# A change to a kernel

A Trainium2 kernel in Tile. Each change is traced through the code before it is run; then its result is given, and at the end why.

## The inputs

From the reference program:

~~~python
D_MODEL = 1024
BATCH = 1
SEQ = 1024
DEPTH = 1
PLE_DIM = 256
MIX_WIDTH = D_MODEL
POOL_WIDTH = MIX_WIDTH // 2
POOL_WINDOWS = (2, 4, 8, 16)
N_POOL_GROUPS = len(POOL_WINDOWS)
POOL_GROUP = POOL_WIDTH // N_POOL_GROUPS
HEAD_DIM = 64
ATTN_WIDTH = MIX_WIDTH - POOL_WIDTH
N_Q_HEADS = ATTN_WIDTH // HEAD_DIM
N_KV_HEADS = 2
GQA_GROUP = N_Q_HEADS // N_KV_HEADS
KV_WIDTH = N_KV_HEADS * HEAD_DIM
IN_WIDTH = POOL_WIDTH + ATTN_WIDTH + 2 * KV_WIDTH
WINDOW = 128
BLOCK = 128
D_FF = 4 * D_MODEL
LN_EPS = 1e-5
DEEPNORM_ALPHA = (2 * DEPTH) ** 0.25
DEEPNORM_BETA = (8 * DEPTH) ** -0.25
NEG_INF = -1e30
kernel_name = "hymba_pool_swa_deepnorm_layer"
_drawn_inputs = setup_inputs
def setup_inputs(seed: int = 0) -> dict:
    key = jax.random.key(seed)
    ks = jax.random.split(key, 16)
    f32 = jnp.float32
    def nrm(k, shape, std):
        return jax.random.normal(k, shape, f32) * std
    return {
        "x": nrm(ks[0], (BATCH, SEQ, D_MODEL), 1.0),
        "p": nrm(ks[1], (DEPTH, BATCH, SEQ, PLE_DIM), 1.0),
        "w_in": nrm(ks[2], (DEPTH, D_MODEL, IN_WIDTH), D_MODEL ** -0.5),
        "w_pool": nrm(ks[3], (DEPTH, N_POOL_GROUPS, POOL_GROUP, POOL_GROUP), POOL_GROUP ** -0.5),
        "pool_scale": 1.0 + nrm(ks[4], (DEPTH, POOL_WIDTH), 0.1),
        "attn_sinks": nrm(ks[5], (DEPTH, N_Q_HEADS), 0.5),
        "w_out": nrm(ks[6], (DEPTH, MIX_WIDTH, D_MODEL), MIX_WIDTH ** -0.5 * DEEPNORM_BETA),
        "ln1_g": 1.0 + nrm(ks[7], (DEPTH, D_MODEL), 0.05),
        "ln1_b": nrm(ks[8], (DEPTH, D_MODEL), 0.02),
        "w_ff1": nrm(ks[9], (DEPTH, D_MODEL, D_FF), D_MODEL ** -0.5),
        "w_ff2": nrm(ks[10], (DEPTH, D_FF, D_MODEL), D_FF ** -0.5 * DEEPNORM_BETA),
        "ln2_g": 1.0 + nrm(ks[11], (DEPTH, D_MODEL), 0.05),
        "ln2_b": nrm(ks[12], (DEPTH, D_MODEL), 0.02),
        "w_ple": nrm(ks[13], (DEPTH, PLE_DIM, D_MODEL), PLE_DIM ** -0.5),
        "w_ple_gate": nrm(ks[14], (DEPTH, D_MODEL, D_MODEL), D_MODEL ** -0.5),
        "b_ple_gate": nrm(ks[15], (DEPTH, D_MODEL), 0.02),
    }
def setup_inputs(seed=0):
    import zlib
    import numpy as np
    out = dict(_drawn_inputs(seed))
    spreads = {}
    factors = {'attn_sinks': 8.0, 'ln1_b': 3.163, 'ln2_b': 3.22, 'b_ple_gate': 8.0}
    for name, (base, spread) in spreads.items():
        noise = np.random.default_rng([zlib.crc32(name.encode()), seed]).standard_normal(out[name].shape)
        drawn = base * np.exp(spread * noise) if base else spread * noise
        out[name] = __import__('jax').numpy.asarray(drawn.astype(out[name].dtype))
    for name, factor in factors.items():
        out[name] = (out[name] * factor).astype(out[name].dtype)
    return out
~~~

## The kernel

This version passes the check below.

~~~python
import concourse.bass as bass
import concourse.tile as tile
from concourse import mybir
from concourse.masks import make_identity
from concourse._compat import with_exitstack
from contextlib import ExitStack
F32 = mybir.dt.float32
F32R = mybir.dt.float32r
AF = mybir.ActivationFunctionType
ALU = mybir.AluOpType
P = 128
D = 1024
S = 1024
HALF = 512
NT = S // P
NK = D // P
DFF = 4096
NPAIR = DFF // P // 2
NQUAD = NPAIR // 2
NH = 8
HD = 64
LN_EPS = 1e-5
ALPHA = 2.0 ** 0.25
WINDOWS = (2, 4, 8, 16)
PAD = 16
SLOPES = [2.0 ** -(h + 1) for h in range(NH)]
FIRST = ((2, 0, 1), (0, 0, 2), (1, 0, 2), (2, 1, 2), (0, 2, 4), (2, 2, 4), (1, 2, 4), (0, 4, 8), (2, 4, 6), (1, 4, 8), (2, 6, 8))
PRODUCTS = {
    1: (((0, 0, 1), (1, 1, 1)), ((0, 0, 1), (1, 1, 1)), ((0, 0, 1), (1, 1, 1))),
    2: (((1, 0, 1), (1, 1, 1)), ((0, 0, 1),), ((1, 0, 1), (1, 1, -1))),
    3: (((0, 0, 1),), ((0, 1, 1), (1, 1, -1)), ((0, 1, 1),)),
    4: (((1, 1, 1),), ((1, 0, 1), (0, 0, -1)), ((1, 0, 1),)),
    5: (((0, 0, 1), (0, 1, 1)), ((1, 1, 1),), ((0, 0, -1), (0, 1, 1))),
    6: (((1, 0, 1), (0, 0, -1)), ((0, 0, 1), (0, 1, 1)), ((1, 1, 1),)),
    7: (((0, 1, 1), (1, 1, -1)), ((1, 0, 1), (1, 1, 1)), ((0, 0, 1),)),
}
SEQUENCE = (1, 5, 4, 3, 7, 6, 2)
MERGE = {7: 4, 6: 3}
QORDER = (6, 7, 0, 1, 2, 3, 4, 5)
NKEEP = 2
STEPS = {
    "a11": ("11", "A", False),
    "s2": ("T2", "B", False),
    "s3": ("T3", "Y", False),
    "s1": ("T1", "Z", False),
    "a12": ("21", "A", True),
    "s4": ("22", "Z", True),
    "a22": ("T4", "Y", True),
}
BLOCK = {"a11": 0, "a12": 1, "a21": 2, "a22": 3}
NPRE = 8
AHEAD = 4
@with_exitstack
def layer(ctx, tc, xT, x, pT, w_in, w_pool, pscale, sinks, w_out, ln1, w1, w2, ln2, w_ple, w_gate, bgate, bias, rcount, out):
    nc = tc.nc
    PSUM = bass.MemoryType.PSUM
    cp = ctx.enter_context(tc.tile_pool(name="cp", bufs=1))
    sb = ctx.enter_context(tc.tile_pool(name="sb", bufs=1))
    uid = [0]
    def nm(s):
        uid[0] += 1
        return f"{s}_{uid[0]}"
    def big(shape, dt=F32R):
        return sb.tile(shape, dt, tag="c", bufs=6, name=nm("c"))
    def wt(shape, dt=F32R):
        return sb.tile(shape, dt, tag="w", bufs=2, name=nm("w"))
    def nat(shape, dt=F32):
        return sb.tile(shape, dt, tag="n", bufs=8, name=nm("n"))
    def stage(shape):
        return sb.tile(shape, F32, tag="st", bufs=2, name=nm("st"))
    def small(shape):
        return sb.tile(shape, F32, tag="sm", bufs=10, name=nm("sm"))
    def high(dst, src, scale=None):
        if scale is None:
            nc.scalar.copy(out=dst, in_=src)
        else:
            nc.scalar.mul(out=dst, in_=src, mul=scale)
    def low(eng, dst, src, hi):
        eng.tensor_tensor(out=dst, in0=src, in1=hi.bitcast(F32), op=ALU.subtract)
    def load_split(dst_h, dst_l, src, shape, eng, st=None):
        st = stage(shape) if st is None else st
        nc.sync.dma_start(out=st, in_=src)
        high(dst_h, st)
        low(eng, dst_l, st, dst_h)
    def mm3(o, ah, al, bh, bl, first, last, more=False):
        nc.tensor.matmul(o, ah, bh, start=first, stop=False, skip_group_check=more)
        nc.tensor.matmul(o, ah, bl, start=False, stop=False, skip_group_check=more)
        nc.tensor.matmul(o, al, bh, start=False, stop=last, skip_group_check=more)
    def add(o, a, b, op=ALU.add):
        nc.vector.tensor_tensor(out=o, in0=a, in1=b, op=op)
    ident = cp.tile([P, P], F32, name="ident")
    make_identity(nc, ident)
    mhalf = cp.tile([P, 1], F32, name="mhalf")
    nc.vector.memset(mhalf, -0.5)
    h_dram = [tc.dram_tile([P, D], F32, name=f"hd{n}") for n in range(NT)]
    f_dram = [tc.dram_tile([P, 2, 2, 2, HALF], F32, name=f"fd{q}") for q in range(NQUAD - NKEEP)]
    pa_ctx = ExitStack()
    pa = pa_ctx.enter_context(tc.tile_pool(name="pa", bufs=1))
    ps_ctx = ExitStack()
    ps = ps_ctx.enter_context(tc.tile_pool(name="ps", bufs=1, space=PSUM))
    def keep(shape, dt=F32R):
        return pa.tile(shape, dt, tag="k", bufs=3, name=nm("k"))
    def tmp(shape, dt=F32):
        return pa.tile(shape, dt, tag="tmp", bufs=1, name=nm("tmp"))
    def row(shape, dt=F32):
        return pa.tile(shape, dt, tag="h", bufs=6, name=nm("h"))
    def acc_ps():
        return ps.tile([P, HALF], F32, tag="mm", bufs=4, name=nm("mm"))
    def tr_ps():
        return ps.tile([P, 4, P], F32, tag="pt", bufs=2, name=nm("pt"))
    xs = [[big([P, 2, 4, HALF]) for _ in range(2)] for _ in range(2)]
    def load_x(t):
        for kp in range(4):
            d = xs[t][kp // 2][:, :, (kp % 2) * 2 : (kp % 2) * 2 + 2, :]
            load_split(d[:, 0], d[:, 1], xT[t, kp], None, nc.vector, nat([P, 2, HALF]))
    def z_mm(o, w, t, k):
        xk = xs[t][k // 4]
        mm3(o, w[:, 0, k, :], w[:, 1, k, :], xk[:, 0, k % 4, :], xk[:, 1, k % 4, :], k == 0, k == NK - 1)
    def z_tile(c, t):
        w = wt([P, 2, NK, P])
        load_split(w[:, 0], w[:, 1], w_in[c], [P, NK, P], nc.vector)
        o = acc_ps()
        for k in range(NK):
            z_mm(o, w, t, k)
        return o
    def z_first():
        w = [wt([P, 2, NK, P]) for _ in range(2)]
        raw = [stage([P, NK, P]) for _ in range(2)]
        xr = [nat([P, 2, HALF]) for _ in range(4)]
        def w_part(c, a, b):
            load_split(w[c][:, 0, a:b], w[c][:, 1, a:b], w_in[c, :, a:b], None, nc.vector, raw[c][:, a:b])
        def x_part(a, b):
            d = xs[0][a // 4][:, :, a % 4 : a % 4 + b - a, :]
            load_split(d[:, 0], d[:, 1], xT[0, a // 2, :, a % 2 : a % 2 + b - a, :], None, nc.vector, xr[a // 2][:, a % 2 : a % 2 + b - a])
        for c, a, b in FIRST:
            if c < 2:
                w_part(c, a, b)
            else:
                x_part(a, b)
        os = [acc_ps() for _ in range(2)]
        for k in range(NK):
            for c in range(2):
                z_mm(os[c], w[c], 0, k)
        return os
    KH = [None] * 2
    def keys(t, o):
        KH[t] = keep([P, 2, 2, HALF])
        for g in range(2):
            r = slice(g * HD, (g + 1) * HD)
            high(KH[t][0:HD, 0, g, :], o[r, :])
            high(KH[t][HD:P, 0, g, :], o[r, :])
            low(nc.vector, KH[t][0:HD, 1, g, :], o[r, :], KH[t][0:HD, 0, g, :])
            low(nc.vector, KH[t][HD:P, 1, g, :], o[r, :], KH[t][HD:P, 0, g, :])
    VV = [None]
    def values(t, o):
        if t == 0:
            VV[0] = keep([P, NT, 2, 2, HD])
        vt = row([P, HALF])
        nc.scalar.copy(out=vt, in_=o)
        pv = tr_ps()
        for b in range(4):
            nc.tensor.transpose(pv[:, b, :], vt[:, b * P : (b + 1) * P], ident)
        v4 = pv.rearrange("p b (g d) -> p b g d", g=2)
        dst = VV[0][:, 4 * t : 4 * t + 4]
        for g in range(2):
            high(dst[:, :, g, 0, :], v4[:, :, g, :])
            low(nc.vector, dst[:, :, g, 1, :], v4[:, :, g, :], dst[:, :, g, 0, :])
    QQ = [[None] * 4 for _ in range(2)]
    def queries(t, half):
        for j in (2 * half, 2 * half + 1):
            o = z_tile(2 + j, t)
            q = nat([P, 2, HALF], F32R)
            QQ[t][j] = q
            for i in range(2):
                r = slice(i * HD, (i + 1) * HD)
                sc = HD ** -0.5 / SLOPES[2 * j + i]
                high(q[0:HD, i, :], o[r, :], sc)
                nc.vector.scalar_tensor_tensor(
                    out=q[HD:P, i, :], in0=o[r, :], scalar=sc, in1=q[0:HD, i, :].bitcast(F32),
                    op0=ALU.mult, op1=ALU.subtract,
                )
    mixA = [None] * 2
    def attention(n):
        t, c = n // 4, (n % 4) * P
        yt = pa.tile([P, 4, P], F32, tag="y", bufs=2, name=nm("y"))
        lo = 0 if n else 1
        k0 = lo * P
        for g in range(2):
            e = pa.tile([P, 4, 2 * P + 1], F32, tag="e", bufs=2, name=nm("e"))
            st = small([P, 16])
            for j in range(2):
                s = ps.tile([P, 2, 2 * P], F32, tag="s", bufs=1, name=nm("s"))
                for i in range(2):
                    ql = QQ[t][2 * g + j][:, i, c : c + P]
                    if n % 4:
                        parts = [(slice(0, 2 * P), KH[t], c - P, 2 * P)]
                    elif n:
                        parts = [(slice(0, P), KH[t - 1], HALF - P, P), (slice(P, 2 * P), KH[t], c, P)]
                    else:
                        parts = [(slice(P, 2 * P), KH[t], c, P)]
                    for dst, kt, kk, kn in parts:
                        nc.tensor.matmul(s[:, i, dst], ql, kt[:, 0, g, kk : kk + kn], start=True, stop=False)
                        nc.tensor.matmul(s[:, i, dst], ql, kt[:, 1, g, kk : kk + kn], start=False, stop=True)
                for i in range(2):
                    h = 4 * g + 2 * j + i
                    nc.vector.tensor_tensor_reduce(
                        out=e[:, 2 * j + i, k0 : 2 * P], in0=s[:, i, k0 : 2 * P], in1=nd[:, k0 : 2 * P],
                        scale=SLOPES[h], scalar=sink_sb[:, h : h + 1], op0=ALU.add, op1=ALU.max,
                        accum_out=st[:, 2 * j + i : 2 * j + i + 1],
                    )
            nc.gpsimd.tensor_copy(out=e[:, :, 2 * P], in_=sink_sb[:, 4 * g : 4 * g + 4])
            nc.vector.tensor_scalar(out=st[:, 4:8], in0=st[:, 0:4], scalar1=-1.0, scalar2=None, op0=ALU.mult)
            for i in range(4):
                nc.scalar.activation(
                    out=e[:, i, k0 : 2 * P + 1], in_=e[:, i, k0 : 2 * P + 1], func=AF.Exp,
                    bias=st[:, 4 + i : 5 + i], scale=1.0, accum_out=st[:, 8 + i : 9 + i],
                )
            nc.vector.reciprocal(out=st[:, 12:16], in_=st[:, 8:12])
            for i in range(4):
                nc.vector.tensor_scalar(
                    out=e[:, i, k0 : 2 * P], in0=e[:, i, k0 : 2 * P], scalar1=st[:, 12 + i : 13 + i], scalar2=None, op0=ALU.mult
                )
            av = ps.tile([P, HALF], F32, tag="av", bufs=1, name=nm("av"))
            for kb in range(lo, 2):
                pt = tr_ps()
                for i in range(4):
                    nc.tensor.transpose(pt[:, i, :], e[:, i, kb * P : (kb + 1) * P], ident)
                pp = pa.tile([P, 2, 4, P], F32R, tag="pp", bufs=2, name=nm("pp"))
                high(pp[:, 0], pt)
                low(nc.vector, pp[:, 1], pt, pp[:, 0])
                blk = n - 1 + kb
                nc.tensor.matmul(av, VV[0][:, blk, g], pp[:, 0], start=(kb == lo), stop=False)
                nc.tensor.matmul(av, VV[0][:, blk, g], pp[:, 1], start=False, stop=(kb == 1))
            yl = pa.tile([P, HALF], F32, tag="yl", bufs=1, name=nm("yl"))
            nc.scalar.copy(out=yl[0:HD], in_=av[HD:P, :])
            nc.vector.tensor_tensor(
                out=yt[g * HD : (g + 1) * HD].rearrange("p a b -> p (a b)"), in0=av[0:HD, :], in1=yl[0:HD], op=ALU.add
            )
        if n % 4 == 0:
            mixA[t] = big([P, 2, 4, HALF])
        m = mixA[t]
        high(m[:, 0, :, c : c + P], yt)
        low(nc.gpsimd, m[:, 1, :, c : c + P], yt, m[:, 0, :, c : c + P])
    mixP = [None] * 2
    wp = pa.tile([P, 2, 4, P], F32R, name="wp")
    halo = pa.tile([P, 4, PAD], F32, name="halo")
    nc.gpsimd.memset(halo, 0.0)
    steps = [(gi, t) for t in range(2) for gi in (3, 2, 1, 0)]
    ahead = []
    def pooling(n):
        for _ in range(n):
            while steps and len(ahead) < 2:
                gi, t = steps.pop(0)
                ahead.append((gi, t, z_tile(6 + gi, t)))
            pool_group(*ahead.pop(0))
    def pool_group(gi, t, o):
        win = WINDOWS[gi]
        u = row([P, PAD + HALF])
        nc.gpsimd.tensor_copy(out=u[:, 0:PAD], in_=halo[:, gi, :])
        nc.scalar.copy(out=u[:, PAD:], in_=o)
        if t == 0:
            nc.gpsimd.tensor_copy(out=halo[:, gi, :], in_=u[:, HALF : HALF + PAD])
        sums = [row([P, PAD + HALF]) for _ in range(2)]
        cur, a, side = 1, u, 0
        while cur < win:
            d0 = 2 * cur - 1
            b = sums[side]
            nc.gpsimd.tensor_tensor(out=b[:, d0:], in0=a[:, d0:], in1=a[:, d0 - cur : PAD + HALF - cur], op=ALU.add)
            a, side, cur = b, 1 - side, 2 * cur
        dd = sums[side][:, PAD:]
        nc.vector.scalar_tensor_tensor(
            out=dd, in0=a[:, PAD:], scalar=1.0 / win, in1=u[:, PAD:], op0=ALU.mult, op1=ALU.subtract
        )
        if t == 0:
            f = win - 1
            nc.gpsimd.tensor_tensor(out=dd[:, 0:f], in0=a[:, PAD : PAD + f], in1=rc[:, 0:f], op=ALU.mult)
            nc.gpsimd.tensor_tensor(out=dd[:, 0:f], in0=dd[:, 0:f], in1=u[:, PAD : PAD + f], op=ALU.subtract)
        dT = tmp([P, 2, HALF], F32R)
        high(dT[:, 0], dd)
        low(nc.gpsimd, dT[:, 1], dd, dT[:, 0])
        y = acc_ps()
        mm3(y, wp[:, 0, gi, :], wp[:, 1, gi, :], dT[:, 0], dT[:, 1], True, True)
        if mixP[t] is None:
            mixP[t] = big([P, 2, 4, HALF])
        m = mixP[t]
        high(m[:, 0, gi, :], y, psc[:, gi : gi + 1])
        nc.vector.scalar_tensor_tensor(
            out=m[:, 1, gi, :], in0=y, scalar=psc[:, gi : gi + 1], in1=m[:, 0, gi, :].bitcast(F32),
            op0=ALU.mult, op1=ALU.subtract,
        )
    first = z_first()
    keys(0, first[0])
    sink_sb = pa.tile([P, NH], F32, name="sink_sb")
    nc.sync.dma_start(out=sink_sb, in_=sinks.partition_broadcast(P))
    psc = pa.tile([P, 4], F32, name="psc")
    nc.sync.dma_start(out=psc, in_=pscale)
    rc = pa.tile([P, PAD], F32, name="rc")
    nc.sync.dma_start(out=rc, in_=rcount.partition_broadcast(P))
    nd = pa.tile([P, 2 * P], F32, name="nd")
    nc.sync.dma_start(out=nd, in_=bias)
    values(0, first[1])
    hn = [None] * NT
    def layer_norm(y, gb, plus):
        st = small([P, 2, 6])
        for i in range(2):
            nc.vector.bn_stats(out=st[:, i, :], in_=y[:, i * HALF : (i + 1) * HALF])
        mv = small([P, 8])
        nc.vector.bn_aggr(out=mv[:, 0:2], in_=st.rearrange("p a b -> p (a b)"))
        v, r0, e, r, m = (mv[:, i : i + 1] for i in range(2, 7))
        nc.vector.tensor_scalar(out=v, in0=mv[:, 1:2], scalar1=LN_EPS, scalar2=None, op0=ALU.add)
        nc.gpsimd.tensor_tensor(out=r0, in0=v, in1=mhalf, op=ALU.pow)
        nc.vector.scalar_tensor_tensor(out=e, in0=r0, scalar=v, in1=r0, op0=ALU.mult, op1=ALU.mult)
        nc.vector.tensor_scalar(out=e, in0=e, scalar1=-0.5, scalar2=1.5, op0=ALU.mult, op1=ALU.add)
        nc.vector.tensor_tensor(out=r, in0=r0, in1=e, op=ALU.mult)
        nc.vector.tensor_scalar(out=m, in0=mv[:, 0:1], scalar1=-1.0, scalar2=None, op0=ALU.mult)
        nc.scalar.activation(out=y, in_=y, func=AF.Identity, bias=m, scale=1.0)
        nc.vector.scalar_tensor_tensor(out=y, in0=y, scalar=r, in1=gb[0], op0=ALU.mult, op1=ALU.mult)
        for i in range(2):
            cs = slice(i * HALF, (i + 1) * HALF)
            plus[i].tensor_tensor(out=y[:, cs], in0=y[:, cs], in1=gb[1][:, cs], op=ALU.add)
    def transposed(y, j, pt):
        for k in range(4):
            kt = 4 * j + k
            nc.tensor.transpose(pt[:, k, :], y[:, kt * P : (kt + 1) * P], ident)
        return pt
    def out_load(dst, dh, kk, st):
        load_split(dst[:, 0], dst[:, 1], w_out[dh, kk], None, nc.gpsimd, st)
    def out_mm(o, n, k, w):
        m = (mixP if k < 4 else mixA)[n // 4]
        c = (n % 4) * P
        mm3(o, m[:, 0, k % 4, c : c + P], m[:, 1, k % 4, c : c + P], w[:, 0, k % 2, :], w[:, 1, k % 2, :], k == 0, k == NK - 1)
    def residual(n, dh, o):
        v = hn[n][:, dh * HALF : (dh + 1) * HALF]
        nc.vector.scalar_tensor_tensor(out=v, in0=v, scalar=ALPHA, in1=o, op0=ALU.mult, op1=ALU.add)
    def out_left(t, staging):
        blocks = range(4 * t, 4 * t + 4)
        for n in blocks:
            hn[n] = nat([P, D])
            nc.sync.dma_start(out=hn[n], in_=x[n * P : (n + 1) * P, :])
        os = [acc_ps() for _ in blocks]
        for k in range(NK):
            if k % 2 == 0:
                w = wt([P, 2, 2, HALF])
                out_load(w, 0, k // 2, staging())
            for n in blocks:
                out_mm(os[n % 4], n, k, w)
        for n in blocks:
            residual(n, 0, os[n % 4])
    wo = []
    def out_right(n):
        o = acc_ps()
        for k in range(NK):
            out_mm(o, n, k, wo[k // 4][:, k // 2 % 2])
        residual(n, 1, o)
    queries(0, 0)
    load_x(1)
    queries(0, 1)
    for n in range(4):
        attention(n)
    queries(1, 0)
    load_split(wp[:, 0], wp[:, 1], w_pool, [P, 4, P], nc.gpsimd)
    pooling(1)
    keys(1, z_tile(0, 1))
    pooling(2)
    queries(1, 1)
    values(1, z_tile(1, 1))
    attention(4)
    pooling(1)
    attention(5)
    pooling(1)
    attention(6)
    pooling(3)
    attention(7)
    pa_ctx.close()
    p1 = ctx.enter_context(tc.tile_pool(name="p1", bufs=1, reuse_waits="tile"))
    def temp(shape=(P, HALF)):
        return p1.tile(list(shape), F32, tag="t", bufs=6, name=nm("t"))
    def part(shape=(P, 2, 4, P), dt=F32R):
        return p1.tile(list(shape), dt, tag="ws", bufs=6, name=nm("ws"))
    def wide(tag, shape, dt):
        return p1.tile(shape, dt, tag=tag, bufs=1, name=nm(tag))
    X = {}
    raw = [None] * 4
    def split_to(name, c, src, eng):
        cs = slice(c * P, (c + 1) * P)
        dh = X[name][:, 0, :, cs]
        high(dh, src)
        low(eng, X[name][:, 1, :, cs], src, dh)
    def tr_av():
        return ps.tile([P, 4, P], F32, tag="av", bufs=1, name=nm("av"))
    def norm1(n):
        t, c = n // 4, n % 4
        layer_norm(hn[n], gb1, (nc.gpsimd, nc.gpsimd))
        a = transposed(hn[n], 0, tr_ps())
        b = transposed(hn[n], 1, tr_av())
        if t == 0:
            raw[c] = nat([P, 2, 4, P])
            nc.scalar.copy(out=raw[c][:, 0], in_=a)
            split_to("11", c, a, nc.vector)
            nc.scalar.copy(out=raw[c][:, 1], in_=b)
            split_to("21", c, b, nc.vector)
        else:
            r12, t1, t2 = (temp((P, 4, P)) for _ in range(3))
            nc.scalar.copy(out=r12, in_=a)
            add(t1, a, raw[c][:, 0], ALU.subtract)
            add(t2, b, t1, ALU.subtract)
            split_to("22", c, b, nc.vector)
            add(r12, b, r12, ALU.subtract)
            split_to("T1", c, t1, nc.gpsimd)
            split_to("T2", c, t2, nc.gpsimd)
            split_to("T3", c, r12, nc.vector)
            nc.gpsimd.tensor_tensor(out=t2, in0=raw[c][:, 1], in1=t2, op=ALU.subtract)
            split_to("T4", c, t2, nc.gpsimd)
        nc.scalar.mul(out=hn[n], in_=hn[n], mul=ALPHA)
        nc.gpsimd.dma_start(out=h_dram[n], in_=hn[n])
    def w_split(src):
        s = part()
        high(s[:, 0], src)
        low(nc.vector, s[:, 1], src, s[:, 0])
        return s
    def prod(o, s, name, more=False):
        xb = X[name]
        for k in range(4):
            mm3(o, s[:, 0, k, :], s[:, 1, k, :], xb[:, 0, k, :], xb[:, 1, k, :], k == 0 and not more, k == 3, more)
    def relu2(dst, src):
        nc.scalar.activation(out=dst, in_=src, func=AF.Relu)
        nc.scalar.activation(out=dst, in_=dst, func=AF.Square)
    def early(p):
        r = wt([P, 2, 4, P], F32)
        nc.sync.dma_start(out=r, in_=w1[p, :, 0:2])
        s = [w_split(r[:, i]) for i in range(2)]
        o = acc_ps()
        prod(o, s[0], "11")
        nc.scalar.copy(out=pre[:, p], in_=o)
        def rest():
            prod(o, s[1], "21", True)
            v = temp()
            relu2(v, o)
            nc.gpsimd.dma_start(out=f_dram[p // 2][:, 0, 0, p % 2], in_=v)
        return rest
    out_left(0, lambda: stage([P, 2, HALF]))
    for j in range(2):
        w = big([P, 2, 2, 2, HALF])
        for i in range(2):
            out_load(w[:, i], 1, 2 * j + i, stage([P, 2, HALF]))
        wo.append(w)
    gb1 = [stage([P, D]) for _ in range(2)]
    for j in range(2):
        nc.sync.dma_start(out=gb1[j], in_=ln1[j].partition_broadcast(P))
    for n in range(4):
        out_right(n)
    X["11"], X["21"] = (big([P, 2, 4, HALF]) for _ in range(2))
    for n in range(4):
        norm1(n)
    out_left(1, lambda: part((P, 2, HALF), F32))
    for n in range(4, NT):
        out_right(n)
    pre = wide("pre", [P, NPRE, HALF], F32)
    X["22"] = wide("x7", [P, 2, 4, HALF], F32R)
    for name in ("T1", "T2", "T3", "T4"):
        X[name] = big([P, 2, 4, HALF])
    rest = early(0)
    for p in range(1, NPRE + 1):
        if p % 2 and p // 2 < 4:
            norm1(4 + p // 2)
        after = early(p) if p < NPRE else None
        rest()
        rest = after
    ps_ctx.close()
    pf = ctx.enter_context(tc.tile_pool(name="pf", bufs=1, space=PSUM, reuse_waits="tile"))
    def bank(shape=(P, HALF)):
        return pf.tile(list(shape), F32, tag="f", bufs=8, name=nm("f"))
    raws, sums = {}, {}
    def source(p, name):
        if p not in raws:
            raws[p] = wt([P, 4, 4, P], F32)
            nc.sync.dma_start(out=raws[p], in_=w1[p])
        r = raws[p]
        if name in BLOCK:
            return r[:, BLOCK[name]]
        if name == "s2":
            sums[p] = stage([P, 2, 4, P])
            add(sums[p][:, 0], r[:, 2], r[:, 3])
            add(sums[p][:, 1], sums[p][:, 0], r[:, 0], ALU.subtract)
        elif name == "s3":
            add(r[:, 2], r[:, 0], r[:, 2], ALU.subtract)
            return r[:, 2]
        elif name == "s4":
            add(sums[p][:, 1], r[:, 1], sums[p][:, 1], ALU.subtract)
        return sums[p][:, 0 if name == "s1" else 1]
    FF = {}
    def hidden_block(p, m, n, make):
        key = (p // 2, m, n)
        if key not in FF:
            FF[key] = nat([P, 2, HALF])
        dst = FF[key][:, p % 2, :]
        make(dst)
        if p % 2 and p // 2 < NQUAD - NKEEP:
            nc.gpsimd.dma_start(out=f_dram[p // 2][:, m, n], in_=FF[key])
    B, U = {}, {}
    def square_sum(u, o):
        def make(dst):
            add(dst, u, o)
            relu2(dst, dst)
        return make
    def square_sum_v(u, o):
        def make(dst):
            add(dst, u, o)
            nc.vector.scalar_tensor_tensor(out=dst, in0=dst, scalar=0.0, in1=dst, op0=ALU.max, op1=ALU.mult)
        return make
    def finish(p, name):
        if name == "a11":
            U[p, 1] = temp()
            nc.scalar.copy(out=U[p, 1], in_=B[p, "A"])
        elif name == "s2":
            U[p, 2] = temp()
            add(U[p, 2], pre[:, p] if p < NPRE else U[p, 1], B[p, "B"])
        elif name == "s3":
            U[p, 3] = temp()
            add(U[p, 3], U[p, 2], B[p, "Y"])
        elif name == "s1":
            hidden_block(p, 1, 1, square_sum(U[p, 3], B[p, "Z"]))
        elif name == "a12":
            hidden_block(p, 0, 0, lambda dst: relu2(dst, B[p, "A"]))
        elif name == "a22":
            hidden_block(p, 1, 0, square_sum(U[p, 2], B[p, "Y"]))
        else:
            hidden_block(p, 0, 1, square_sum_v(U[p, 2], B[p, "Z"]))
    order = []
    for p in range(NPAIR - 2):
        order += [(p, name) for name in STEPS if p >= NPRE or name not in ("a11", "a12")]
    for name in STEPS:
        order += [(p, name) for p in (NPAIR - 2, NPAIR - 1)]
    ready = {}
    for i in range(len(order) + AHEAD):
        if i < len(order):
            ready[i] = w_split(source(*order[i]))
        if i < AHEAD:
            continue
        p, name = order[i - AHEAD]
        xb, where, more = STEPS[name]
        if not more:
            B[p, where] = bank()
        prod(B[p, where], ready.pop(i - AHEAD), xb, more)
        finish(p, name)
    def incoming(shape=(P, 2, HALF)):
        return part(shape, F32)
    hidden = {}
    def hid(q, t, k):
        return hidden[q][:, k, t] if q in hidden else FF[q, k, t]
    SIGN = {1: ALU.add, -1: ALU.subtract}
    units = [(i, q) for i in SEQUENCE for q in QORDER]
    blocks, operands = {}, {}
    right = wide("x7", [P, 2, 2, 2, HALF], F32R)
    def fetch(u):
        i, q = units[u]
        tb = PRODUCTS[i][1]
        first = incoming()
        nc.sync.dma_start(out=first, in_=w2[q, tb[0][0], tb[0][1]])
        blocks[u] = [first]
        if len(tb) == 2:
            src = w2[q, tb[1][0], tb[1][1]]
            if tb[1][2] == 1:
                nc.gpsimd.dma_start(out=first, in_=src, accum_op=ALU.add)
            else:
                second = incoming()
                nc.sync.dma_start(out=second, in_=src)
                blocks[u].append(second)
    def split2(s, src):
        high(s[:, 0], src)
        low(nc.vector, s[:, 1], src, s[:, 0])
        return s
    def prepare(u):
        i, q = units[u]
        ta = PRODUCTS[i][0]
        a = hid(q, *ta[0][:2])
        if len(ta) == 2:
            sa = stage([P, 2, HALF])
            eng = nc.gpsimd if i in (6, 2) else nc.vector
            eng.tensor_tensor(out=sa, in0=a, in1=hid(q, *ta[1][:2]), op=SIGN[ta[1][2]])
            a = sa
        b = blocks[u]
        if len(b) == 2:
            add(b[0], b[0], b[1], ALU.subtract)
        operands[u] = split2(wt([P, 2, 2, HALF]), a), split2(right[:, u % 2], b[0])
    def multiply(u, banks):
        i, q = units[u]
        a, b = operands.pop(u)
        first, last, more = q == QORDER[0], q == QORDER[-1], i in MERGE
        for r in range(2):
            for c in range(4):
                cs = slice(c * P, (c + 1) * P)
                mm3(banks[c], a[:, 0, r, cs], a[:, 1, r, cs], b[:, 0, r, :], b[:, 1, r, :], first and r == 0 and not more, last and r == 1, more)
    acc = []
    def gather(i, c, bk):
        copies = {}
        for t, dh, sign in PRODUCTS[i][2]:
            n, cs = 4 * t + c, slice(dh * HALF, (dh + 1) * HALF)
            if i in (7, 6, 2):
                add(acc[n][:, cs], acc[n][:, cs], bk, SIGN[sign])
                continue
            if sign not in copies:
                copies[sign] = temp()
                high(copies[sign], bk, None if sign == 1 else -1.0)
            nc.gpsimd.dma_start(out=h_dram[n][:, cs], in_=copies[sign], accum_op=ALU.add)
    gates = {}
    def gate_load(j):
        if j == 0:
            gates["b"] = nat([P, D])
            nc.sync.dma_start(out=gates["b"], in_=bgate.partition_broadcast(P))
        w = gates[j] = big([P, 2, 2, D])
        src = w_gate[2 * j * P :] if j < 4 else (w_ple, pT)[j - 4]
        for k in range(2):
            load_split(w[:, 0, k], w[:, 1, k], src[k * P : (k + 1) * P, :], None, nc.vector, incoming((P, D)))
    def gate_in(n):
        h2 = wt([P, 2, NK, P])
        for j in range(2):
            pt = transposed(acc[n], j, bank((P, 4, P)))
            dh = h2[:, 0, 4 * j : 4 * j + 4, :]
            high(dh, pt)
            low(nc.vector, h2[:, 1, 4 * j : 4 * j + 4, :], pt, dh)
        return h2
    def norm2(n):
        layer_norm(acc[n], gb2, (nc.gpsimd, nc.vector))
    for u in range(3):
        fetch(u)
    prepare(0)
    banks_of, pending = {}, []
    for u, (i, q) in enumerate(units):
        k = QORDER.index(q)
        if u < NQUAD - NKEEP:
            hidden[u] = big([P, 2, 2, 2, HALF], F32)
            nc.sync.dma_start(out=hidden[u], in_=f_dram[u])
        if u + 3 < len(units):
            fetch(u + 3)
        if u + 1 < len(units):
            prepare(u + 1)
        if k == 0:
            banks_of[i] = banks_of[MERGE[i]] if i in MERGE else [bank() for _ in range(4)]
        if i == 2 and k == 7:
            h2s = [gate_in(0)]
        multiply(u, banks_of[i])
        if i != 2 or k >= 5:
            for _ in range(2):
                if pending:
                    pending.pop(0)()
        if k == 7:
            pending += [lambda c=c, i=i: gather(i, c, banks_of[i][c]) for c in range(4)]
        if i == 7 and k == 3:
            quarter = wide("pre", [P, 4, D], F32)
            for n in range(4):
                acc.append(quarter[:, n])
                nc.sync.dma_start(out=acc[n], in_=h_dram[n])
        if i == 6:
            if k == 0:
                gb2 = [incoming((P, D)) for _ in range(2)]
                for j in range(2):
                    nc.sync.dma_start(out=gb2[j], in_=ln2[j].partition_broadcast(P))
            if k in (2, 4, 6):
                norm2(k // 2 - 1)
        if i == 2:
            if k == 0:
                norm2(3)
            if k == 2:
                for n in range(4, NT):
                    acc.append(nat([P, D]))
                    nc.sync.dma_start(out=acc[n], in_=h_dram[n])
            if k >= 2:
                gate_load(k - 2)
    for piece in pending:
        piece()
    b3, wl, pTs = gates["b"], gates[4], gates[5]
    for n in range(4, NT):
        norm2(n)
    for n in range(NT):
        if n + 1 < NT:
            h2s.append(gate_in(n + 1))
        h2 = h2s[n]
        cols = [slice(0, HALF), slice(HALF, D)] if n < NT - 1 else [slice(0, HALF), slice(HALF, HALF + HALF // 2), slice(HALF + HALF // 2, D)]
        def ple(cs):
            o = bank()[:, 0 : cs.stop - cs.start]
            for k in range(2):
                pk = pTs[:, :, k, n * P : (n + 1) * P]
                mm3(o, pk[:, 0], pk[:, 1], wl[:, 0, k, cs], wl[:, 1, k, cs], k == 0, k == 1)
            return o
        def gate(cs):
            o = bank()[:, 0 : cs.stop - cs.start]
            for k in range(NK):
                w = gates[k // 2]
                mm3(o, h2[:, 0, k, :], h2[:, 1, k, :], w[:, 0, k % 2, cs], w[:, 1, k % 2, cs], k == 0, k == NK - 1)
            return o
        def result(cs, gt, pl):
            sg = temp()[:, 0 : cs.stop - cs.start]
            nc.vector.tensor_tensor(out=sg, in0=b3[:, cs], in1=gt, op=ALU.add)
            nc.scalar.activation(out=sg, in_=sg, func=AF.Sigmoid)
            nc.vector.tensor_tensor(out=sg, in0=sg, in1=pl, op=ALU.mult)
            nc.vector.tensor_tensor(out=sg, in0=sg, in1=acc[n][:, cs], op=ALU.add)
            nc.sync.dma_start(out=out[n * P : (n + 1) * P, cs], in_=sg)
        if n == 0:
            gts = [gate(cs) for cs in cols]
            for cs, gt in zip(cols, gts):
                result(cs, gt, ple(cs))
        else:
            for cs in cols:
                pl = ple(cs)
                result(cs, gate(cs), pl)
_NAMES = ["xT", "x", "pT", "w_in", "w_pool", "pscale", "sinks", "w_out", "ln1", "w1", "w2", "ln2", "w_ple", "w_gate", "bgate", "bias", "rcount"]
def _layout(x, p, w_in, w_pool, pool_scale, attn_sinks, w_out, ln1_g, ln1_b, w_ff1, w_ff2, ln2_g, ln2_b, w_ple, w_ple_gate, b_ple_gate):
    import numpy as np
    x, p, w_in, w_pool, w_out, w_ff1, w_ff2, w_ple, w_ple_gate = (np.asarray(a) for a in (x, p, w_in, w_pool, w_out, w_ff1, w_ff2, w_ple, w_ple_gate))
    xT = x[0].T.reshape(4, 2, P, 2, HALF).transpose(3, 0, 2, 1, 4)
    win = w_in[0].reshape(NK, P, 10, P).transpose(2, 1, 0, 3)[[8, 9, 4, 5, 6, 7, 0, 1, 2, 3]]
    wpool = w_pool[0].transpose(1, 0, 2)
    psc = np.asarray(pool_scale)[0].reshape(4, P).T
    rows = np.concatenate([np.arange(512)] + [512 + h * HD + np.arange(HD) for i in range(4) for h in (i, 4 + i)])
    wo = w_out[0][rows].reshape(4, 2, P, 2, HALF).transpose(3, 0, 2, 1, 4)
    w1 = w_ff1[0].reshape(2, 4, P, NPAIR, 2, P).transpose(3, 2, 4, 0, 1, 5).reshape(NPAIR, P, 4, 4, P)
    w2 = w_ff2[0].reshape(NQUAD, 2, 2, P, 2, HALF).transpose(0, 2, 4, 3, 1, 5)
    dist = np.arange(P)[:, None] + P - np.arange(2 * P)[None, :]
    band = (dist >= 0) & (dist < P)
    bias = np.where(band, -dist, -1e33).astype(np.float32)
    rcount = (1.0 / np.arange(1, PAD + 1)).astype(np.float32)
    return {
        "xT": xT, "x": x[0], "pT": p[0, 0].T, "w_in": win, "w_pool": wpool, "pscale": psc, "sinks": np.asarray(attn_sinks)[0],
        "w_out": wo, "ln1": np.stack([np.asarray(ln1_g)[0], np.asarray(ln1_b)[0]]), "w1": w1, "w2": w2,
        "ln2": np.stack([np.asarray(ln2_g)[0], np.asarray(ln2_b)[0]]), "w_ple": w_ple[0], "w_gate": w_ple_gate[0],
        "bgate": np.asarray(b_ple_gate)[0], "bias": bias, "rcount": rcount,
    }
def kernel(**inputs):
    import numpy as np
    import concourse.bacc as bacc
    from concourse.bass_utils import run_bass_kernel_spmd
    nc = bacc.Bacc("TRN2", target_bir_lowering=False, num_devices=1, dynamic_dma_scratch_size=1024)
    arrays, args = {}, []
    laid = _layout(**inputs)
    for name in _NAMES:
        a = np.ascontiguousarray(laid[name])
        arrays[f"in_{name}"] = a
        args.append(nc.dram_tensor(f"in_{name}", a.shape, mybir.dt.from_np(a.dtype), kind="ExternalInput").ap())
    out = nc.dram_tensor("out_0", (S, D), F32, kind="ExternalOutput").ap()
    with tile.TileContext(nc, schedule_with_timeline_sim=True) as tc:
        layer(tc, *args, out)
    r = run_bass_kernel_spmd(nc, [arrays], core_ids=[0])
    return r.results[0]["out_0"].reshape(1, S, D)
~~~

## The check

Each version is built for the chip and then run in the instruction-level simulator with its race detector on. The run must end, and the outputs must be finite and agree with the reference within bounds. A version can fail by a data race, a semaphore race, a deadlock, NaN or inf, wrong values, a read of memory that it has not written, or a refusal by the build. The simulator fills memory that was never written with NaN and refuses most reads of bytes that still belong to an earlier tile. Tile gives a tile its slot at its first write; tiles of one tag take their slots in the order in which the code first writes them, while other ready work may be reordered; a deadlock over slots is found when the kernel is built.

## Change 1, to the kernel above

~~~diff
--- before.py
+++ after.py
@@ -70,6 +70,10 @@
         return sb.tile(shape, F32, tag="st", bufs=2, name=nm("st"))
     def small(shape):
         return sb.tile(shape, F32, tag="sm", bufs=10, name=nm("sm"))
+    nat([P, D])
+    stage([P, D])
+    wt([P, 2, NK, P])
+    small([P, 16])
     def high(dst, src, scale=None):
         if scale is None:
             nc.scalar.copy(out=dst, in_=src)
@@ -334,9 +338,6 @@
         nc.vector.scalar_tensor_tensor(out=v, in0=v, scalar=ALPHA, in1=o, op0=ALU.mult, op1=ALU.add)
     def out_left(t, staging):
         blocks = range(4 * t, 4 * t + 4)
-        for n in blocks:
-            hn[n] = nat([P, D])
-            nc.sync.dma_start(out=hn[n], in_=x[n * P : (n + 1) * P, :])
         os = [acc_ps() for _ in blocks]
         for k in range(NK):
             if k % 2 == 0:
@@ -344,7 +345,12 @@
                 out_load(w, 0, k // 2, staging())
             for n in blocks:
                 out_mm(os[n % 4], n, k, w)
-        for n in blocks:
+        return os
+    def residual_left(t, os):
+        for n in range(4 * t, 4 * t + 4):
+            hn[n] = nat([P, D])
+            nc.sync.dma_start(out=hn[n], in_=x[n * P : (n + 1) * P, :])
+        for n in range(4 * t, 4 * t + 4):
             residual(n, 0, os[n % 4])
     wo = []
     def out_right(n):
@@ -438,7 +444,7 @@
             relu2(v, o)
             nc.gpsimd.dma_start(out=f_dram[p // 2][:, 0, 0, p % 2], in_=v)
         return rest
-    out_left(0, lambda: stage([P, 2, HALF]))
+    residual_left(0, out_left(0, lambda: stage([P, 2, HALF])))
     for j in range(2):
         w = big([P, 2, 2, 2, HALF])
         for i in range(2):
@@ -450,9 +456,10 @@
     for n in range(4):
         out_right(n)
     X["11"], X["21"] = (big([P, 2, 4, HALF]) for _ in range(2))
+    os = out_left(1, lambda: part((P, 2, HALF), F32))
     for n in range(4):
         norm1(n)
-    out_left(1, lambda: part((P, 2, HALF), F32))
+    residual_left(1, os)
     for n in range(4, NT):
         out_right(n)
     pre = wide("pre", [P, NPRE, HALF], F32)
@@ -531,27 +538,10 @@
         order += [(p, name) for name in STEPS if p >= NPRE or name not in ("a11", "a12")]
     for name in STEPS:
         order += [(p, name) for p in (NPAIR - 2, NPAIR - 1)]
-    ready = {}
-    for i in range(len(order) + AHEAD):
-        if i < len(order):
-            ready[i] = w_split(source(*order[i]))
-        if i < AHEAD:
-            continue
-        p, name = order[i - AHEAD]
-        xb, where, more = STEPS[name]
-        if not more:
-            B[p, where] = bank()
-        prod(B[p, where], ready.pop(i - AHEAD), xb, more)
-        finish(p, name)
     def incoming(shape=(P, 2, HALF)):
         return part(shape, F32)
-    hidden = {}
-    def hid(q, t, k):
-        return hidden[q][:, k, t] if q in hidden else FF[q, k, t]
-    SIGN = {1: ALU.add, -1: ALU.subtract}
     units = [(i, q) for i in SEQUENCE for q in QORDER]
     blocks, operands = {}, {}
-    right = wide("x7", [P, 2, 2, 2, HALF], F32R)
     def fetch(u):
         i, q = units[u]
         tb = PRODUCTS[i][1]
@@ -566,6 +556,26 @@
                 second = incoming()
                 nc.sync.dma_start(out=second, in_=src)
                 blocks[u].append(second)
+    ready = {}
+    for i in range(len(order) + AHEAD):
+        if i == len(order) - 3:
+            fetch(0)
+            fetch(1)
+        if i < len(order):
+            ready[i] = w_split(source(*order[i]))
+        if i < AHEAD:
+            continue
+        p, name = order[i - AHEAD]
+        xb, where, more = STEPS[name]
+        if not more:
+            B[p, where] = bank()
+        prod(B[p, where], ready.pop(i - AHEAD), xb, more)
+        finish(p, name)
+    hidden = {}
+    def hid(q, t, k):
+        return hidden[q][:, k, t] if q in hidden else FF[q, k, t]
+    SIGN = {1: ALU.add, -1: ALU.subtract}
+    left, right = (wide(tag, [P, 2, 2, 2, HALF], F32R) for tag in ("pre", "x7"))
     def split2(s, src):
         high(s[:, 0], src)
         low(nc.vector, s[:, 1], src, s[:, 0])
@@ -582,7 +592,7 @@
         b = blocks[u]
         if len(b) == 2:
             add(b[0], b[0], b[1], ALU.subtract)
-        operands[u] = split2(wt([P, 2, 2, HALF]), a), split2(right[:, u % 2], b[0])
+        operands[u] = split2(left[:, u % 2], a), split2(right[:, u % 2], b[0])
     def multiply(u, banks):
         i, q = units[u]
         a, b = operands.pop(u)
@@ -596,7 +606,7 @@
         copies = {}
         for t, dh, sign in PRODUCTS[i][2]:
             n, cs = 4 * t + c, slice(dh * HALF, (dh + 1) * HALF)
-            if i in (7, 6, 2):
+            if t == 0 or i in (6, 2):
                 add(acc[n][:, cs], acc[n][:, cs], bk, SIGN[sign])
                 continue
             if sign not in copies:
@@ -613,17 +623,16 @@
         for k in range(2):
             load_split(w[:, 0, k], w[:, 1, k], src[k * P : (k + 1) * P, :], None, nc.vector, incoming((P, D)))
     def gate_in(n):
-        h2 = wt([P, 2, NK, P])
+        h2 = [part((P, NK, P)) for _ in range(2)]
         for j in range(2):
             pt = transposed(acc[n], j, bank((P, 4, P)))
-            dh = h2[:, 0, 4 * j : 4 * j + 4, :]
+            dh = h2[0][:, 4 * j : 4 * j + 4, :]
             high(dh, pt)
-            low(nc.vector, h2[:, 1, 4 * j : 4 * j + 4, :], pt, dh)
+            low(nc.vector, h2[1][:, 4 * j : 4 * j + 4, :], pt, dh)
         return h2
     def norm2(n):
         layer_norm(acc[n], gb2, (nc.gpsimd, nc.vector))
-    for u in range(3):
-        fetch(u)
+    fetch(2)
     prepare(0)
     banks_of, pending = {}, []
     for u, (i, q) in enumerate(units):
@@ -631,6 +640,14 @@
         if u < NQUAD - NKEEP:
             hidden[u] = big([P, 2, 2, 2, HALF], F32)
             nc.sync.dma_start(out=hidden[u], in_=f_dram[u])
+        if u == 4:
+            for j in range(2):
+                pair = wt([P, 2, D], F32)
+                nc.gpsimd.tensor_copy(out=pair[:, 0, 0:1], in_=blocks[u][0][:, 0, 0:1])
+                nc.gpsimd.tensor_copy(out=pair[:, 1, 0:1], in_=blocks[u][0][:, 0, 0:1])
+                for n in (2 * j, 2 * j + 1):
+                    acc.append(pair[:, n % 2])
+                    nc.sync.dma_start(out=acc[n], in_=h_dram[n])
         if u + 3 < len(units):
             fetch(u + 3)
         if u + 1 < len(units):
@@ -646,11 +663,6 @@
                     pending.pop(0)()
         if k == 7:
             pending += [lambda c=c, i=i: gather(i, c, banks_of[i][c]) for c in range(4)]
-        if i == 7 and k == 3:
-            quarter = wide("pre", [P, 4, D], F32)
-            for n in range(4):
-                acc.append(quarter[:, n])
-                nc.sync.dma_start(out=acc[n], in_=h_dram[n])
         if i == 6:
             if k == 0:
                 gb2 = [incoming((P, D)) for _ in range(2)]
@@ -687,7 +699,7 @@
             o = bank()[:, 0 : cs.stop - cs.start]
             for k in range(NK):
                 w = gates[k // 2]
-                mm3(o, h2[:, 0, k, :], h2[:, 1, k, :], w[:, 0, k % 2, cs], w[:, 1, k % 2, cs], k == 0, k == NK - 1)
+                mm3(o, h2[0][:, k, :], h2[1][:, k, :], w[:, 0, k % 2, cs], w[:, 1, k % 2, cs], k == 0, k == NK - 1)
             return o
         def result(cs, gt, pl):
             sg = temp()[:, 0 : cs.stop - cs.start]
~~~

### Trace

**Step 1. The hunks in order.**
- Four unassigned tiles, tags "n", "st", "w", "sm", at the top of the kernel.
- `out_left` returns its four "mm" banks. `residual_left` now creates `hn`, loads `x` and adds.
- `out_left(1)` moves before `norm1(0..3)`, and its residual comes after.
- `fetch` and `incoming` move above the ready loop. `fetch(0)` and `fetch(1)` run at `i == len(order) - 3`, on tag "ws".
- `left` becomes a wide tile in tag "pre", in place of `wt` for operand a.
- `gather` adds into `acc` for `t == 0`. `acc[0..3]` become halves of two "w" tiles loaded at `u == 4`. `quarter` is removed.
- `gate_in` takes two "ws" tiles instead of one "w" tile, and `gate` indexes them accordingly.

**Step 2. Unwritten placeholders.** Do `nat([P, D])`, `stage([P, D])`, `wt([P, 2, NK, P])` and `small([P, 16])` take a slot or enlarge one? Their bytes per partition are 4096, 4096, 8192 and 64. The largest existing tiles of those tags have the same sizes: `nat([P, 2, HALF])` 4096, `stage([P, NK, P])` 4096, `wt([P, 4, 4, P])` 8192 and `small([P, 16])` 64. A slot is given at the first write and nothing writes or reads these four, so they hold none. The tags may be laid out in a different address order, but the total does not grow.

**Step 3. The left half of the output projection.** Are the "mm" banks short? `out_left(1)` opens four, the tag has four, and `out_right(3)` came before it. Between opening and `residual_left(1, os)` only `norm1(0..3)` runs, and its PSUM comes from `tr_ps()` and `tr_av()`, tags "pt" and "av". `out_right(4)` asks for "mm" only after the four residuals. No cycle arises.

Tag "n" is written in the order hn0–3, raw0–3, hn4–7, with 8 slots. hn4 takes a slot of hn0–3, whose last access is `nc.gpsimd.dma_start(out=h_dram[n], in_=hn[n])`, issued earlier. For tag "c", `out_left(1)` reads mixP[1] and mixA[1]. X11 and X21 need the slots of mixP[0] and mixA[0], last read by `out_right(3)`. The two `wo` tiles and the t=1 mixes fill the other four until `out_right(7)`, and T1–T4 are written after that. `residual` reads `hn[n]` after its DMA load, and both are tracked.

**Step 4. Does the early fetch overfill "ws" (6 slots)?** Unit 0 and unit 1 have i=1, whose second operand is `((0, 0, 1), (1, 1, 1))`, so each uses one tile plus an accumulating DMA. On entering i = L-3, the splits L-7 to L-4 are live: 4. With f0 and f1 that makes 6. `w_split` of L-3 must wait for `prod` of L-7, which stands later in the code.

Does that product wait on the split? L-7 is the eighth of the last fourteen entries, (15, "s1"), opening bank Z15. The last pairs hold A, B, Y and Z twice, 8 of 8 banks, and the earlier contents of that bank were read by `finish` calls of older pairs. The product needs its own split, X["T1"] and that bank, none of them produced from split L-3. The PE is free to do it while ACT waits. Splits L-2 and L-1 need products L-6 and L-5 likewise. f2 follows once another product ends. This is a delay and not a cycle.

**Step 5. Names.** `fetch` uses `units`, `blocks`, `incoming` and `w2`, all defined above the loop. `acc`, `left`, `right` and `hid` exist before `prepare(0)`.

**Step 6. `left` in "pre".** It is 2·2·2·512·4 = 16384 bytes, and the old `pre` was 8·512·4 = 16384. The last reader of `pre` is `finish(7, "s2")`, long before `prepare(0)`. `prepare(u+1)` writes half (u+1)%2 while `multiply(u)` reads half u%2. For u=0, 1, 2: unit 2 writes half 0 in trip 1, after `multiply(0)` is recorded, so the write-after-read is tracked. The last, unit 55, uses half 1. `split2` indexes a `[P, 2, 2, HALF]` view, as it did before. With `quarter` gone, no second claimant of "pre" remains.

**Step 7. `acc[0..3]`.** Who writes `pair`? The Pool copies write one column in each half, reading `blocks[4][0][:, 0, 0:1]`, shape [P, 1]. That tile was fetched in trip 1 and prepared in trip 3; its release covers this reader too. GpSimd touches only SBUF here. The DMAs then write all 1024 columns of each half, ordered as write after write. Tag "w" has two slots, last held by raws[14] and raws[15], whose splits are all issued. After that no `wt` call remains: `prepare` uses `left`, and `gate_in` uses `part`. Both pairs can stay to the end.

Could ws and w deadlock on each other? The copy needs a block that has arrived and a freed w slot. Neither raws reader needs the block.

**Step 8. Do the sums stay complete?** i=1 gathers in trips 8 and 9, after the load at 4. Its t=0 part goes to `acc`, and its t=1 part to `h_dram[4+c]`. i=5: both t=0, signs -1 and +1, `subtract` giving acc - bk. i=4: t=1 in DRAM. i=3: t=0. i=7: t=0. i=6 and i=2: t=1 in `acc`. No DRAM accumulate to h_dram[0..3] remains after their load, so none is lost. h_dram[4..7] are loaded at i=2, k=2, after the i=4 accumulates. The i=6 gathers are held by `if i != 2 or k >= 5`, so `acc[4]` exists. `norm2(0)` at i=6, k=2 comes after the four i=7 gathers, popped at k=0 and 1.

The banks number 8: i=4's set waits for the i=1 gathers, which need `acc` loaded, and that load depends on nothing later.

**Step 9. `gate_in` in "ws".** Each half is 8·128·4 = 4096 bytes, the tag's size. gb2 holds 2 slots until `norm2(7)`. At i=2, k=7: gate_load(4)'s two are finished, h2(0) takes 2 and gate_load(5) takes 2: 6 in all. `gate_in(1)` takes gate_load(5)'s slots or gb2's, both released by work that does not need h2(1). `gate_in(2)` stands before the matmuls of n=1 but after `gate` of n=0, so h2(0) is free, and gb2's two are too. The last call is `gate_in(7)` in trip n=6. Every plane `h2[0][:, k, :]`, k=0..7, is written by j=0 (0–3) and j=1 (4–7). The operands are F32R from SBUF, as the product needs.

**Step 10. Weighing.** No fault was found. The riskiest new access is the accumulation into `acc[n]` from the first product on. It is closed by `if u == 4:` standing before the first pops at u=8, with the DMA load tracked on the same bytes. The next risk is the seven claims on six "ws" slots at L-3, closed by `prod` of L-7 not depending on the waiting split. A small doubt stays over how the builder treats tiles that are never written. The forecast is a pass.

Verdict before the run: it passes the check (chance of passing: 86 in 100).

### Result

The version passed the check. It also gave the right result on a Trainium2 chip.

## Why change 1 passed

A near version deadlocked:

~~~text
DeadlockException: Deadlock detected!
Tile w_877_6858 (needed by I-6864, InstTensorCopy from kernel.py::79) is waiting for a slot of tag 'w' of pool 'sb' (bufs=2); all of that tag's slots are held by w_717_4971, w_718_4974.
If the tiles on a line above must be live at the same time, raise bufs= for their tag or give some of them another tag.
  line 748, in kernel: with tile.TileContext(nc, schedule_with_timeline_sim=True) as tc:
~~~

From that version to this one (the hunks that bear on the fault; 4 others are left out):

~~~diff
--- before.py
+++ after.py
@@ -621,10 +624,10 @@
             load_split(w[:, 0, k], w[:, 1, k], src[k * P : (k + 1) * P, :], None, nc.vector, incoming((P, D)))
     def gate_in(n):
-        h2 = wt([P, 2, NK, P])
+        h2 = [part((P, NK, P)) for _ in range(2)]
         for j in range(2):
             pt = transposed(acc[n], j, bank((P, 4, P)))
-            dh = h2[:, 0, 4 * j : 4 * j + 4, :]
+            dh = h2[0][:, 4 * j : 4 * j + 4, :]
             high(dh, pt)
-            low(nc.vector, h2[:, 1, 4 * j : 4 * j + 4, :], pt, dh)
+            low(nc.vector, h2[1][:, 4 * j : 4 * j + 4, :], pt, dh)
         return h2
     def norm2(n):
@@ -638,7 +641,9 @@
             hidden[u] = big([P, 2, 2, 2, HALF], F32)
             nc.sync.dma_start(out=hidden[u], in_=f_dram[u])
-        if u == 3:
+        if u == 4:
             for j in range(2):
                 pair = wt([P, 2, D], F32)
+                nc.gpsimd.tensor_copy(out=pair[:, 0, 0:1], in_=blocks[u][0][:, 0, 0:1])
+                nc.gpsimd.tensor_copy(out=pair[:, 1, 0:1], in_=blocks[u][0][:, 0, 0:1])
                 for n in (2 * j, 2 * j + 1):
                     acc.append(pair[:, n % 2])
@@ -695,5 +700,5 @@
             for k in range(NK):
                 w = gates[k // 2]
-                mm3(o, h2[:, 0, k, :], h2[:, 1, k, :], w[:, 0, k % 2, cs], w[:, 1, k % 2, cs], k == 0, k == NK - 1)
+                mm3(o, h2[0][:, k, :], h2[1][:, k, :], w[:, 0, k % 2, cs], w[:, 1, k % 2, cs], k == 0, k == NK - 1)
             return o
         def result(cs, gt, pl):
~~~

The easiest place to break is tag "w", with two slots. At `u == 4` both go to `pair = wt([P, 2, D], F32)`. These two tiles are `acc[0..3]`, which `gate_in` and `result` read until the tail, so neither frees early.

The change holds because nothing claims "w" afterwards: `operands[u] = split2(left[:, u % 2], a)` and `h2 = [part((P, NK, P)) for _ in range(2)]`, which `gate` reads as `h2[0]` and `h2[1]`.

The near version kept `h2 = wt([P, 2, NK, P])`. Its message names `w_877_6858`, needed by an `InstTensorCopy`, with both slots held by `w_717_4971` and `w_718_4974`. Likely these are an h2 tile, written first by `high(dh, pt)`, and the two pairs. Even the first `gate_in(0)` needs a slot while `result` must still read `acc[0]` at the end, and that result needs `gate` on h2: a cycle. The rule, all slots of a tag held by tiles still to be used, comes from the message.

The split of `out_left` and the Pool copies before the loads do not touch this claim. That the move to `u == 4` is irrelevant to it is read from the code, not run separately.

The trace in hindsight. Step 7 decided it: "After that no `wt` call remains", with "`gate_in` uses `part`", is exactly what separates this version from the deadlocked one. Step 9 then closes the cost of the move: gb2 2, h2(0) 2 and gate_load(5) 2 make 6 of 6 "ws" slots. The result settles the doubt over never-written placeholder tiles left open in step 10, and the seven claims on six slots of step 4, which were a delay only.

To carry over. When tiles that live to the end of a kernel are moved into a tag with as many slots as those tiles, check that every later request on that tag has been moved elsewhere, and recount the tag that receives it.
